# A change to a kernel

A Trainium2 kernel in raw Bass. Each change is traced through the code before it is run; then its result is given, and at the end why.

## The inputs

From the reference program:

~~~python
D_MODEL = 1024
BATCH = 1
SEQ = 512
DEPTH = 1
DEC_BATCH = 8
DEC_SEQ = 4
PAST_LEN = 1024
PAGE_SIZE = 128
NSA_HEADS = 8
NSA_KV = 2
HEAD_DIM = 64
NSA_GROUP = NSA_HEADS // NSA_KV
NSA_W = NSA_HEADS * HEAD_DIM
CMP_STRIDE = 16
CMP_LEN = 2 * CMP_STRIDE
CMP_HID = 128
SEL_BLK = 64
SEL_TOPK = 16
WINDOW = 512
Q_BLOCK = 64
ROPE_THETA = 500000.0
ROPE_DIM = HEAD_DIM // 4
HG_HEADS = 4
HG_DK = 128
HG_DV = 128
HG_W = HG_HEADS * HG_DV
HG_CHUNK = 32
MIX_W = NSA_W + HG_W
MEM_LEN = 256
CA_HEADS = 4
CA_HD = D_MODEL // CA_HEADS
FFN_HID = -(-8 * D_MODEL // (3 * 256)) * 256
IN_SIZES = [NSA_W, 3 * NSA_HEADS] + [NSA_KV * HEAD_DIM] * 6 + [HG_W] * 4
N_IN = sum(IN_SIZES)
EPS = 1e-6
FORCE_SCORE = 1e4
NEG = -1e30
kernel_name = "hymba_nsa_hgrn2_decoder_step"
~~~

The reference program's inputs, by name, type and shape:

~~~text
x_prompt: float32 [1, 512, 1024]
x_sample: float32 [8, 4, 1024]
cache_cmp_k: float32 [1, 80, 128, 2, 64]
cache_cmp_v: float32 [1, 80, 128, 2, 64]
cache_sel_k: float32 [1, 80, 128, 2, 64]
cache_sel_v: float32 [1, 80, 128, 2, 64]
cache_win_k: float32 [1, 8, 512, 2, 64]
cache_win_v: float32 [1, 8, 512, 2, 64]
state_hgrn: float32 [1, 8, 4, 128, 128]
cache_mem_k: float32 [1, 8, 256, 4, 256]
cache_mem_v: float32 [1, 8, 256, 4, 256]
page_table: int32 [8, 8]
mem_prompt: float32 [1, 256, 1024]
norm_mix: float32 [1, 1024]
w_in: float32 [1, 1024, 3352]
cmp_pe_k: float32 [1, 32, 64]
cmp_w1_k: float32 [1, 2048, 128]
cmp_w2_k: float32 [1, 128, 64]
cmp_pe_v: float32 [1, 32, 64]
cmp_w1_v: float32 [1, 2048, 128]
cmp_w2_v: float32 [1, 128, 64]
nsa_out_norm: float32 [1, 512]
hg_lb_logits: float32 [2, 512]
hg_out_norm: float32 [1, 512]
w_out: float32 [1, 1024, 1024]
norm_ca: float32 [1, 1024]
norm_mem: float32 [1, 1024]
ca_wq: float32 [1, 1024, 1024]
ca_wk: float32 [1, 1024, 1024]
ca_wv: float32 [1, 1024, 1024]
ca_wo: float32 [1, 1024, 1024]
norm_ffn: float32 [1, 1024]
ffn_w_gate: float32 [1, 1024, 2816]
ffn_w_up: float32 [1, 1024, 2816]
ffn_w_down: float32 [1, 2816, 1024]
final_norm: float32 [1024]
~~~

## The kernel

This version passes the check below. Parts that the changes do not touch are left out, as marked.

~~~python
from contextlib import ExitStack
import numpy as np
import concourse.bass as bass
from concourse import mybir
F32 = mybir.dt.float32
F32R = mybir.dt.float32r
I32 = mybir.dt.int32
ALU = mybir.AluOpType
ACT = mybir.ActivationFunctionType
AX = mybir.AxisListType.X
P = 128
DM = 1024
KT = DM // P
SEQ = 512
DB, DS = 8, 4
NSMP = DB * DS
TOK = SEQ + NSMP
HALF = TOK // 2
QT = SEQ // P
# ... lines 20 to 22 left out
NH, NG, HD = 8, 2, 64
NR = NH // NG
GW = NG * HD
# ... lines 26 to 28 left out
WIN = 512
CHID = 128
HH, HK = 4, 128
MEM = 256
CH, CD = 4, 256
# ... lines 34 to 43 left out
C_Q, C_G, C_CK, C_SK, C_WK, C_HQ, C_HF, C_HI, C_HG = 0, 512, 536, 792, 1048, 1304, 1816, 2328, 2840
# ... lines 45 to 48 left out
ROWV = 88
V_MIX, V_CA, V_MEM, V_FFN, V_FIN, V_NSA, V_HG, V_LB, V_PEK, V_PEV = 0, 8, 16, 24, 32, 40, 44, 48, 56, 72
def constants():
    f = np.float32
    rows = np.arange(P)
# ... lines 54 to 80 left out
    grp = b4 * 8 + (rows % 32 // 16) * 4 + t4
    parts["gsum"] = grp[:, None] == grp[None, :]
    parts["jidx"] = np.tile(np.arange(16), (P, 1))
    parts["isg"] = np.stack([rows % 32 // 16 == 0, rows % 32 // 16 == 1], 1)
    parts["page_row"] = rows[:, None] % PROWS
    parts["bsel"] = (rows[:, None] // DS == np.arange(DB)[None, :])
    at, cols = {}, []
    n = 0
    for k, v in parts.items():
        at[k] = (n, v.shape[1])
        n += v.shape[1]
# ... lines 92 to 98 stand in the diff
    return [8] if g4 == 2 else [4 * g4 + j for j in range(4)]
def plan():
    ring, last, chunks = [], {}, []
    splits, free, signalled = [], [], [0]
    def item(*n):
        ring.append(n)
    def chunk(*n):
        chunks.append(n)
    def used(*n):
        last[n] = len(ring) - 1
# ... lines 109 to 113 left out
    def by_feature(c, n):
        chunk(c, n)
        for m in range(2):
            item(c, 2 * n + m)
            half(c, n, m, key=(c, 2 * n + m))
# ... lines 119 to 192 left out
        half(c, 1, key=(c, "s"))
# ... lines 194 to 205 left out
    item("dS", 0)
    item("dS", 1)
    item("o", 0)
    for h in range(HH):
# ... lines 210 to 218 stand in the diff
            chunk(c, n)
            item(c, n)
            half(c, n, 0)
            half(c, n, 1, key=(c, n))
            if c == "wk" and n == 0:
# ... lines 224 to 227 left out
        for x in steps:
            for u in range(2):
                item("cx", x, u)
    for n in range(4):
# ... lines 232 to 237 stand in the diff
    item("cPT", 0)
    item("cO", 0)
    item("cS", 2)
    item("cPT", 1)
    item("cO", 1)
# ... lines 243 to 246 left out
    item("cO", 2)
# ... lines 248 to 267 left out
    hold = [("h",) + x for x in CGROUPS] + [("o", i, g) for i in range(QT) for g in range(NG)]
# ... lines 269 to 281 left out
def build(nc, a, out, cat):
    ring, hold, chunk_last, chunks, splits, split_free, raws, heads = plan()
    ctx = ExitStack()
    with ctx:
        sems = {}
        def sem(name):
            if name not in sems:
                sems[name] = ctx.enter_context(nc.semaphore(name))
            return sems[name]
        base = {}
        def sb(name, cols):
            base[name] = nc.sbuf_base
            return ctx.enter_context(nc.sbuf_tensor(name, [P, cols], F32))
        RING = [ctx.enter_context(nc.psum_tensor(f"ring{k}", [P, 1024], F32)) for k in range(3)]
        HOLD = ctx.enter_context(nc.psum_tensor("hold", [P, 1024], F32))
        psum_full = sem("psum_full")
        psum_free = [sem(f"psum_free{k}") for k in range(3)]
        hold_full, hold_free = sem("hold_full"), sem("hold_free")
        X = sb("x_res", KT * TOK)[:, :].rearrange("p (k t) -> p k t", k=KT)
        H = sb("h_norm", KT * TOK)[:, :].rearrange("p (k t) -> p k t", k=KT)
        MX = sb("mix", KT * TOK)[:, :].rearrange("p (k t) -> p k t", k=KT)
        W = sb("w_ring", WRING * WSLOT)[:, :].rearrange("p (s n) -> p s n", s=WRING)
        CST = sb("cst", sum(n for _, n in cat.values()))
        GV = sb("vectors", ROWV)
# ... lines 306 to 315 left out
        WH, WL = [ctx.enter_context(nc.sbuf_tensor(n, [P, 2048], F32R))[:, :].rearrange("p (s n) -> p s n", s=2)
# ... lines 317 to 319 left out
        def take(phase, n, first=None):
# ... lines 321 to 372 left out
        T = [None] + [take("hg", HH * n).rearrange("p (h n) -> p h n", h=HH)
# ... lines 374 to 411 left out
        OPH, OPL = [rounded(n, base[over], KT * TOK).rearrange("p (k t) -> p k t", k=KT)
                    for n, over in (("operand_hi", "h_norm"), ("operand_lo", "mix"))]
        MNH, MNL = [rounded(n, base["arena"] + 4 * at, 2048).rearrange("p (k n) -> p k n", k=KT)
# ... lines 415 to 432 left out
        scr_g = nc.dram_tensor("scr_gates", (NSMP, 24), F32, kind="Internal").ap()
        scr_o = nc.dram_tensor("scr_o", (NSMP, NSAW), F32, kind="Internal").ap()
        def wsl(name):
            n = chunks[name]
            return W[:, n % WRING, :], wload[n % WRING], 16 * (n // WRING + 1)
        wload = [sem(f"weights_in{k}") for k in range(WRING)]
        rgather = [sem(f"raw_gathered{k}") for k in range(2 * RAWS)]
        rload = [sem(f"raw_in{k}") for k in range(RAWS)]
        wkv_in = [sem(f"window_in{k}") for k in range(2 * RAWS)]
        cload = [sem(f"cross_in{k}") for k in range(6)]
        sload = [sem(f"state_in{k}") for k in range(HH)]
# ... lines 444 to 452 stand in the diff
            return name[0] != "c" or name[2] < 8
        def raw_slot(name):
            return raws[name] % RAWS if name[0] == "c" else name[2] + (RAWS if name[0] == "sv" else 0)
        def raw_count(name):
            same = [x for x in raws if raw_slot(x) == raw_slot(name) and gathered_tile(x) == gathered_tile(name)]
            return (rgather if gathered_tile(name) else rload)[raw_slot(name)], 16 * (same.index(name) + 1)
        def raw_free(e, name):
            kind, rd, b = name
            if kind == "c" or (kind, rd) == ("sk", 0):
# ... lines 462 to 483 left out
        def half_of(T, x, kk=KT, cols=P):
            return T[:, x % 2, 0:kk * cols].rearrange("p (k n) -> p k n", k=kk)
        def split_slot_free(e, x):
            if x < 2:
                return
            kind, what = split_free[x - 2]
# ... lines 490 to 493 left out
        class SplitsLo:
            def __init__(self, e, ops, first):
                self.e, self.ops, self.x = e, ops, first
            def upto(self, x):
                while self.x <= x:
                    w, kk, cols, _, _ = split_view(list(splits)[self.x])
                    self.e.wait_ge(sem("weights_hi"), self.x + 1)
                    self.ops.tensor_tensor(half_of(WL, self.x, kk, cols), w,
                                           half_of(WH, self.x, kk, cols).bitcast(F32), ALU.subtract).then_inc(
                                               sem("weights_lo"), 1)
# ... lines 504 to 508 left out
        def evac(e, key):
            e.wait_ge(psum_free[ring[key] % 3], ring[key] // 3 + 1)
        def slot(key):
            return RING[ring[key] % 3]
        def freed(key):
            return psum_free[ring[key] % 3]
        block = ctx.enter_context(nc.Block())
        @block.tensor
        def _(pe):
            mm, tr = nc.tensor.matmul, nc.tensor.transpose
            def open_item(key):
                i = ring[key]
                if i >= 3:
                    pe.wait_ge(psum_free[i % 3], i // 3)
                return RING[i % 3]
# ... lines 524 to 539 left out
            passes = ((0, 0), (0, 1), (1, 0))
# ... lines 541 to 544 left out
                    pe.wait_ge(sem("weights_lo"), x + 1)
# ... lines 546 to 567 left out
            def nothing(k):
# ... lines 569 to 571 left out
                pe.wait_ge(sem("weights_lo"), x + 1)
# ... lines 573 to 581 left out
            def feature_major(c, n, ready=nothing):
                for m in range(2):
                    ps = open_item((c, 2 * n + m))
                    split_product((c, n, m), ps, range(KT), OPH, OPL, ready if m == 0 else nothing,
                                  True, True).then_inc(psum_full, 1)
# ... lines 587 to 642 left out
            def cmp_transpose(kv, n):
# ... lines 644 to 646 left out
                rows = P if n < 8 else SEQ // 8
# ... lines 648 to 815 left out
            def selected_scores(rd):
# ... lines 817 to 819 left out
                for c in range(2):
                    for b in range(4):
                        rows = slice(32 * b, 32 * b + 32)
# ... lines 823 to 964 left out
            def hg_output(h):
# ... lines 966 to 978 left out
                mm(ps[:, 512:TOK], hi[0:NSMP, QT, hs], AS_[0:NSMP, h, :], start=False, stop=True,
                   skip_group_check=True).then_inc(psum_full, 1)
            def hg_sum(h):
                ps = open_item(("osum", h))
                pe.wait_ge(sem("o_squares"), h + 1)
                for hf in range(2):
                    last = mm(ps[:, hf * 512:hf * 512 + HALF], ones[:, :], hK[:, h, hf * HALF:(hf + 1) * HALF],
                              start=True, stop=True)
                last.then_inc(psum_full, 1)
            def sample_state(h):
                open_hold(("dSs", h))
                pe.wait_ge(sem("v_diag"), h + 1)
                for c in range(2):
                    last = mm(HOLD[:, c * 512:(c + 1) * 512], kltok[0:NSMP, h, QT, :],
                              Vbd[0:NSMP, h % 2, c * 512:(c + 1) * 512], start=True, stop=True)
                last.then_inc(hold_full, 1)
            hg_output(0)
# ... lines 996 to 1004 stand in the diff
                for k in range(4):
                    for m in range(2):
# ... lines 1007 to 1016 stand in the diff
            for c in ("wk", "wv"):
                for n in range(4):
                    ps = open_item((c, n))
                    for hf in range(2):
                        x = splits[(c, n, hf)]
                        pe.wait_ge(sem("weights_lo"), x + 1)
                        for m in range(2):
                            for k in range(KH):
                                for i, (pw, px) in enumerate(passes):
                                    last = mm(ps[:, m * 256:(m + 1) * 256],
# ... lines 1027 to 1030 left out
                        last.then_inc(psum_full if hf else sem("half_used"), 1)
# ... lines 1032 to 1054 left out
            def sample_scores(x):
# ... lines 1056 to 1066 left out
                last.then_inc(hold_full if x == 7 else sem("cross_keys_used"), 1)
# ... lines 1068 to 1135 left out
            for pair in ((0, 2), (4, 6), (1, 3), (5, 7)):
# ... lines 1137 to 1139 left out
                for hf in range(2):
                    for j in range(2):
                        for b in pair:
                            q = 32 * (b // 2)
                            last = mm(HOLD[q:q + 32, hf * 512:(hf + 1) * 512], yPT[:, j, b, :],
                                      cross_in("v", b)[0][:, j, hf * 512:(hf + 1) * 512], start=(b % 2 == 0 and j == 0),
                                      stop=(b % 2 == 1 and j == 1))
                last.then_inc(hold_full if b == DB - 1 else sem("cross_values_used"), 1)
            ps = open_item(("csO",))
            pe.wait_ge(hold_free, hold[("cO",)] + 1)
            for d in range(KT):
# ... lines 1151 to 1157 stand in the diff
            def hidden(k):
                pe.wait_ge(sem("hidden"), k + 1)
            for n in range(FT // 2):
                feature_major("ffg", n, normed(2) if n == 0 else nothing)
                feature_major("ffu", n)
            for n in range(4):
                ps2 = [open_item(("ffd", 2 * n)), open_item(("ffd", 2 * n + 1))]
                for kc in range(3):
                    for m in range(2):
                        split_product(("ffd", n, kc, m), ps2[m], range(8 * kc, min(8 * kc + 8, FT)), HIDH, HIDL,
                                      hidden if n == 0 and m == 0 else nothing, kc == 0, kc == 2).then_inc(
# ... lines 1169 to 1183 left out
            first = open_item(("y", 0))
# ... lines 1185 to 1189 left out
            final_rows(first, 0, (KT - 1,)).then_inc(psum_full, 1)
            for tt in range(1, QT + 1):
                final_rows(open_item(("y", tt)), tt, range(KT)).then_inc(psum_full, 1)
        class Steps:
            def __init__(self, e, name):
                self.e, self.s, self.n = e, sem(name), 0
            def __call__(self, ins):
                ins.then_inc(self.s, 1)
# ... lines 1198 to 1203 left out
        def p4(ps, cols=256):
            return ps[:, 0:4 * cols].rearrange("p (t n) -> p t n", t=4)
        @block.scalar
        def _(act):
            fn = nc.scalar.activation
            step = Steps(act, "act_step")
            COPY, EXP = ACT.Copy, ACT.Exp
# ... lines 1211 to 1213 left out
            def copy_out(key, out_, in_):
                full(act, key)
                fn(out_, in_, COPY).then_inc(freed(key), 1)
# ... lines 1217 to 1223 left out
            def split_to(x):
                while split_next[0] <= x:
                    y = split_next[0]
                    w, kk, cols, loaded, c = split_view(list(splits)[y])
                    act.wait_ge(loaded, c)
                    split_slot_free(act, y)
                    fn(half_of(WH, y, kk, cols), w, COPY).then_inc(sem("weights_hi"), 1)
                    split_next[0] += 1
# ... lines 1232 to 1319 left out
            def cmp_rows(x, j):
                kv, g4 = CGROUPS[x]
                rows = P if g4 < 2 else SEQ // 8
# ... lines 1323 to 1329 left out
                for g in range(NG):
                    for e in range(2):
                        ins = fn(dst[e * HD:(e + 1) * HD, :, g, :], from_[g * HD:(g + 1) * HD, :, e, :], COPY)
# ... lines 1333 to 1367 left out
            def exps(n):
# ... lines 1369 to 1371 left out
                for s in range(2):
                    at = (g * NR + r) * 3 + 1 + s
                    ins = fn(Pb[:, n % 2, s * 512:s * 512 + L], ps[:, s * 512:s * 512 + L], EXP,
# ... lines 1375 to 1429 left out
            def forget(h):
                key = ("hf", h)
                full(act, key)
                fn(two(hK[:, h, :]), halves(slot(key)), EXP, scale=-1.0).then_inc(freed(key), 1)
# ... lines 1434 to 1446 left out
            act.sem_inc(sem("nsa_squares"), 1)
            rsqrt(rs5[:, 0:QT], sm5[:, 0:QT])
            rsqrt(rs5[0:NSMP, QT:QT + 1], sm5[0:NSMP, QT:QT + 1])
            act.sem_inc(sem("act_phase"), 1)
# ... lines 1451 to 1462 left out
            for h in range(HH):
# ... lines 1464 to 1466 left out
                fn(two(hF[:, h, :]), halves(slot(key)), COPY).then_inc(freed(key), 1)
# ... lines 1468 to 1470 left out
            def mixed_hi(k):
                fn(OPH[:, k, :], MX[:, k, :], COPY).then_inc(sem("mixed_hi"), 1)
# ... lines 1473 to 1475 left out
            for h in range(HH):
                key = ("klT", h)
                full(act, key)
                step(fn(kltok[:, h, 0:QT, :], slot(key)[:, 0:512].rearrange("p (c n) -> p c n", c=4), COPY))
                fn(kltok[0:NSMP, h, QT, :], slot(key)[0:NSMP, 512:640], COPY).then_inc(freed(key), 1)
# ... lines 1481 to 1484 left out
            rsqrt(mrs, msm)
            def out_squares(h):
                key = ("o", h)
# ... lines 1488 to 1503 stand in the diff
            def mem_out(c, n):
                copy_out((c, n), (mst if c == "wk" else mv)[:, :, n * 256:(n + 1) * 256],
                         slot((c, n))[:, 0:512].rearrange("p (m n) -> p m n", m=2))
            split_to(WK + 3)
            mem_out("wk", 0)
            split_to(WK + 4)
            act.wait_ge(sem("dve_phase"), 2)
            act.wait_ge(sem("store_phase"), 1)
            rsqrt(RSTD[:, :], MEAN[:, :])
            split_to(WK + 5)
# ... lines 1514 to 1530 left out
            def cross_exps(i):
                key = ("cS", i)
                act.wait_ge(sem("cross_max"), i + 1)
                for h in range(CH):
                    x = 4 * (i % 2) + h
                    ins = fn(xP[:, i % 2, h * MEM:(h + 1) * MEM], slot(key)[:, h * MEM:(h + 1) * MEM], EXP,
                             bias=xnm[:, x:x + 1], scale=CSCALE, accum_out=xden[:, x:x + 1])
                    if h == CH - 1:
                        ins.then_inc(freed(key), 1)
# ... lines 1540 to 1570 left out
            for b2 in range(2):
                ins = fn(yPT[:, :, b2::2, 16 * b2:16 * b2 + 16],
                         slot(key)[:, 0:MEM].rearrange("p (j b c n) -> p j b c n", j=2, b=DB // 2, c=2)[:, :, :, b2, :],
                         COPY)
                if b2:
                    ins.then_inc(freed(key), 1)
                else:
# ... lines 1578 to 1600 stand in the diff
            for k in range(KT):
                act.wait_ge(sem("squares"), KT + k + 1)
                fn(OPH[:, k, :], X[:, k, :], COPY, scale=GV[:, V_FFN + k:V_FFN + k + 1]).then_inc(sem("normed_hi"), 1)
            rsqrt(RSTD[:, :], MEAN[:, :])
            act.wait_ge(sem("dve_phase"), 3)
            act.wait_ge(sem("store_phase"), 2)
            F0 = splits[("ffg", 0, 0)]
            for n in range(FT // 2):
# ... lines 1609 to 1614 left out
                for m in range(2):
# ... lines 1616 to 1618 left out
                    fn(HIDH[:, j, :], htmp, COPY).then_inc(sem("hidden_hi"), 1)
# ... lines 1620 to 1622 left out
            for tt in range(0, QT + 1, 2):
# ... lines 1624 to 1626 left out
                fn(ymid[0:n, tt, :], slot(key)[0:n, :], COPY, scale=rs5[0:n, tt:tt + 1]).then_inc(freed(key), 1)
        @block.vector
        def _(dve):
            v = nc.vector
            tt_, ts, stt, cp = v.tensor_tensor, v.tensor_scalar, v.scalar_tensor_tensor, v.tensor_copy
            step = Steps(dve, "dve_step")
            gain_at = [V_MIX, V_CA, V_FFN, V_FIN]
            def square(n, k):
# ... lines 1635 to 1639 left out
                if k == KT - 2:
                    dve.sem_inc(sem("square_sums"), 1)
# ... lines 1642 to 1649 left out
            def inverse_rms(key, n, width, scratch, beside=None):
                full(dve, key)
                if n == TOK:
                    ts(two(MEAN[:, :]), halves(slot(key)), 1.0 / width, EPS, ALU.mult, ALU.add).then_inc(freed(key), 1)
                else:
                    ts(MEAN[:, 0:n], slot(key)[:, 0:n], 1.0 / width, EPS, ALU.mult, ALU.add).then_inc(freed(key), 1)
                evac(dve, key)
                dve.sem_inc(sem("mean_in"), 1)
# ... lines 1658 to 1732 left out
            for rot in range(2):
                for r in range(NR):
                    evac(dve, ("qT", rot, r))
                src = qrT if rot else qT
# ... lines 1737 to 1742 left out
            def pe_column(kv):
# ... lines 1744 to 1748 left out
                src = GV[:, V_PEK + 16 * kv:V_PEK + 16 * kv + 16].rearrange("p (h e m) -> p h e m", h=2, e=2)
                dst = XKP.rearrange("p (m a s e) -> p a s e m", m=4, a=3, e=2)[:, 2, 0:2]
                for half in range(2):
                    ins = cp(dst[:, half], src[:, half])
# ... lines 1753 to 1780 left out
            for g in range(NG):
                ins = tt_(c4[:, g], ps4[:, g], bc(cst("cadd"), 1, NR), ALU.add)
# ... lines 1783 to 1867 left out
            def sample_scores(rd):
# ... lines 1869 to 1871 left out
                for q in range(2):
                    ins = tt_(sS[:, q * 512:(q + 1) * 512].rearrange("p (j k e) -> p j k e", j=4, k=16),
# ... lines 1874 to 1943 left out
            dve.sem_inc(sem("dve_phase"), 1)
# ... lines 1945 to 1979 left out
            def take_sample_scores():
# ... lines 1981 to 1984 left out
                for L in (1, 2):
# ... lines 1986 to 1991 left out
                    ins = v.copy_predicated(acc, m, data)
# ... lines 1993 to 2001 left out
            for L in range(1, 7):
# ... lines 2003 to 2006 left out
                if L == 1:
                    dve.sem_inc(sem("forget_used"), 1)
# ... lines 2009 to 2012 left out
            dve.sem_inc(sem("gates_ready"), 1)
            for f in range(4):
                key = ("nT", f)
                full(dve, key)
                ts(MX[:, f, :], slot(key)[:, 0:TOK], GV[:, V_NSA + f:V_NSA + f + 1], None,
                   ALU.mult).then_inc(freed(key), 1)
# ... lines 2019 to 2021 left out
            dve.sem_inc(sem("scores_done"), 1)
            def mixed_lo(k):
                dve.wait_ge(sem("mixed_hi"), k + 1)
                tt_(OPL[:, k, :], MX[:, k, :], OPH[:, k, :].bitcast(F32), ALU.subtract).then_inc(sem("mixed"), 1)
# ... lines 2026 to 2028 left out
            for p in range(2):
                key = ("dS", p)
                full(dve, key)
                for c in range(QT):
                    dve.wait_ge(sem("state_steps"), 8 * p + 2 * c)
                    for x in range(2):
                        h, at = 2 * p + x, (x * QT + c) * HK
                        if c:
                            ins = stt(Sst[:, h, c, :], Sst[:, h, c - 1, :], T[7][:, h, c:c + 1],
                                      slot(key)[:, at:at + HK], ALU.mult, ALU.add)
                        else:
                            ins = cp(Sst[:, h, 0, :], slot(key)[:, at:at + HK])
                        ins.then_inc(sem("state_steps"), 1)
                dve.wait_ge(sem("state_steps"), 8 * p + 8)
                dve.sem_inc(freed(key), 1)
            def out_taken(h):
                key = ("o", h)
                dve.wait_ge(sem("o_squares"), h + 1)
                stt(MX[:, 4 + h, :], slot(key)[:, 0:TOK], GV[:, V_HG + h:V_HG + h + 1], hG[:, h, :], ALU.mult,
                    ALU.mult).then_inc(freed(key), 1)
            def out_mean(h):
                key = ("osum", h)
                full(dve, key)
                ts(two(MN[h % 2]), halves(slot(key)), 1.0 / HK, EPS, ALU.mult, ALU.add).then_inc(freed(key), 1)
                evac(dve, key)
                dve.sem_inc(sem("mean_in"), 1)
            def out_scaled(h):
                refine(RS[h % 2], MN[h % 2], hsc)
                evac(dve, ("o", h))
                tt_(MX[:, 4 + h, :], MX[:, 4 + h, :], RS[h % 2], ALU.mult).then_inc(sem("hg_out"), 1)
            def state_new(h):
                dve.wait_ge(hold_full, hold[("dSs", h)] + 1)
                dve.wait_ge(sem("state_scaled"), h + 1)
                tt_(S0[:, h, :], S0[:, h, :], HOLD[:, :], ALU.add).then_inc(hold_free, 1)
                dve.wait_ge(hold_free, hold[("dSs", h)] + 1)
                dve.sem_inc(sem("state_new"), 1)
            dve.wait_ge(sem("mem_squares"), 2)
            step(ts(msm, mss, 1.0 / DM, EPS, ALU.mult, ALU.add))
            dve.sem_inc(sem("mean_in"), 1)
            out_taken(0)
            refine(mrs, msm, mtm)
            for m in range(2):
                ts(mst[:, m, :], mst[:, m, :], mrs[:, m:m + 1], None, ALU.mult).then_inc(sem("mem_scaled"), 1)
# ... lines 2072 to 2102 stand in the diff
                    full(dve, key)
                    tt_(two(X[:, m, :]), two(X[:, m, :]), halves(slot(key)), ALU.add).then_inc(freed(key), 1)
                    evac(dve, key)
                    square(n_norm, m)
# ... lines 2107 to 2112 stand in the diff
                        dve.wait_ge(sem("weights_lo"), WK)
                        mem_lo.upto(WK)
            mem_lo = SplitsLo(dve, v, WK)
            residual("wout", 1)
# ... lines 2117 to 2119 left out
            def keys_out(x, *parts):
                for u in parts:
# ... lines 2122 to 2125 left out
                    cp(KT4[2 * (x % 2) + u], slot(key)[:, :]).then_inc(freed(key), 1)
# ... lines 2127 to 2134 left out
            def cross_scaled(i):
# ... lines 2136 to 2139 left out
                tt_(xp, xp, bc(xden[:, x], 2, MEM), ALU.mult).then_inc(sem("cross_probs"), 1)
# ... lines 2141 to 2150 left out
            dve.sem_inc(sem("cross_diag"), 1)
# ... lines 2152 to 2165 left out
            dve.wait_ge(hold_full, hold[("cS",)] + 1)
            step(v.tensor_reduce(xmx[:, 0:1], HOLD[:, 0:MEM], AX, ALU.max))
            ts(msc[:, 0:1], xmx[:, 0:1], -CSCALE, None, ALU.mult).then_inc(sem("cross_smp_max"), 1)
            dve.wait_ge(hold_free, hold[("cS",)] + 1)
            step(v.reciprocal(msc[:, 1:2], msc[:, 1:2]))
            ts(yP, yP, msc[:, 1:2], None, ALU.mult).then_inc(sem("cross_smp"), 1)
# ... lines 2172 to 2178 stand in the diff
                dve.wait_ge(sem("normed_hi"), KT * 2 + k + 1)
                stt(OPL[:, k, :], X[:, k, :], GV[:, V_FFN + k:V_FFN + k + 1], OPH[:, k, :].bitcast(F32), ALU.mult,
                    ALU.subtract).then_inc(sem("normed"), 1)
            inverse_rms(("sum", 2), TOK, DM, SQ[2][:, 0, :])
            dve.wait_ge(sem("act_phase"), 2)
            dve.wait_ge(sem("store_phase"), 2)
            for n in range(FT // 2):
                for m in range(2):
# ... lines 2187 to 2189 left out
                    tt_(two(t), two(RSTD[:, :]), halves(slot(key)), ALU.mult).then_inc(freed(key), 1)
                    evac(dve, key)
                    dve.sem_inc(sem("gate_in"), 1)
# ... lines 2193 to 2195 left out
                for m in range(2):
# ... lines 2197 to 2203 left out
                    dve.sem_inc(freed(key), 1)
                    dve.wait_ge(sem("hidden_hi"), j + 1)
                    tt_(HIDL[:, j, :], htmp, HIDH[:, j, :].bitcast(F32), ALU.subtract).then_inc(sem("hidden"), 1)
# ... lines 2207 to 2213 left out
            dve.sem_inc(sem("mean_in"), 1)
            refine(rs5, sm5, t5)
            dve.sem_inc(sem("final_rstd"), 1)
            for tt in range(1, QT, 2):
                key = ("y", tt)
                full(dve, key)
                ts(ymid[:, tt, :], slot(key)[:, :], rs5[:, tt:tt + 1], None, ALU.mult).then_inc(freed(key), 1)
        @block.gpsimd
        def _(pool):
# ... lines 2223 to 2227 left out
            def gather(count):
                for name in gather_list[gathered[0]:gathered[0] + count]:
                    raw_free(pool, name)
                    if name[0] == "c":
                        src, b = a["cache_cmp_" + "kv"[name[1]]], name[2]
                    else:
                        src, b = a["cache_sel_" + name[0][1]], 4 * name[1] + name[2]
# ... lines 2235 to 2311 left out
            def state_scaled(h):
                full(pool, ("o", h))
                x = S0[:, h, :].rearrange("p (b e) -> p b e", b=DB)
                g.tensor_tensor(x, x, bc(T[2][:, h, SEQ // DS:TOK // DS], 2, HK), ALU.mult).then_inc(
                    sem("state_scaled"), 1)
            def state_out(h):
                pool.wait_ge(sem("state_new"), h + 1)
                g.dma_start(out["s_hgrn"][0, :, h].rearrange("b d e -> d b e"),
                            S0[:, h, :].rearrange("p (b e) -> p b e", b=DB)).then_inc(sem("hg_stored"), 16)
            for n in range(2):
                for b in range(DB):
                    rows = (WIN - DS) * GW
                    src = a["cache_win_" + "kv"[n]].rearrange("l b t g d -> (l b) (t g d)")[b, DS * GW:WIN * GW]
                    dst = out["s_win_" + "kv"[n]].rearrange("l b t g d -> (l b) (t g d)")[b, 0:rows]
                    g.dma_start(dst.rearrange("(a n) -> a n", a=16),
                                src.rearrange("(a n) -> a n", a=16)).then_inc(sem("win_out"), 16)
# ... lines 2328 to 2344 left out
            pool.sem_inc(sem("store_phase"), 1)
            pool.wait_ge(sem("dve_phase"), 2)
            g.memset(qbc.rearrange("p k b n -> p (k b n)"), 0.0).then_inc(sem("cross_cleared"), 1)
            for c, name, src in (("wk", "p_mem_k", mst), ("wv", "p_mem_v", mv)):
                if c == "wv":
                    pool.wait_ge(sem("weights_lo"), WQ)
# ... lines 2351 to 2354 left out
                g.dma_start(out[name].rearrange("l b (m p) h d -> p (l b m) (h d)", p=P), src).then_inc(
                    sem("mem_k_out" if c == "wk" else "mem_v_out"), 16)
# ... lines 2357 to 2362 left out
            pool.sem_inc(sem("store_phase"), 1)
            lo.upto(len(splits) - 1)
            pool.wait_ge(sem("win_out"), 16 * 2 * DB)
        @block.sync
        def _(sp):
            def cols(name, at, n):
                return a[name][0, :, at:at + n].rearrange("(k p) n -> p k n", p=P)
            src = {("cmp",): cols("w_in", C_CK, 256), ("sel",): cols("w_in", C_SK, 256),
                   ("win",): cols("w_in", C_WK, 256), ("gate",): cols("w_in", C_G, 24)}
            for n in range(2):
                src[(f"q{n}",)] = cols("w_in", C_Q + 256 * n, 256)
                src[(f"hi{n}",)] = cols("w_in", C_HI + 256 * n, 256)
                src[("w1", n)] = a["cmp_w1_" + "kv"[n]][0].rearrange("(k p) n -> p k n", p=P)
                for c, at in (("hf", C_HF), ("hq", C_HQ), ("hg", C_HG)):
                    src[(c, n)] = cols("w_in", at + 256 * n, 256)
            for n in range(4):
                for c, name in (("wout", "w_out"), ("wk", "ca_wk"), ("wv", "ca_wv"), ("wq", "ca_wq"), ("wo", "ca_wo")):
                    src[(c, n)] = cols(name, 256 * n, 256)
                for k in range(3):
# ... lines 2382 to 2387 stand in the diff
            order = list(chunks)
            def weights(name):
                n = chunks[name]
                if n >= WRING:
# ... lines 2392 to 2397 stand in the diff
                kk, w = s.shape[1], s.shape[2]
                dst, loaded, _ = wsl(name)
                sp.dma_start(dst[:, 0:kk * w].rearrange("p (k n) -> p k n", k=kk), s).then_inc(loaded, 16)
            def prompt_rows(kv):
                name = ("c", kv, 8)
                raw_free(sp, name)
                sp.wait_ge(sem("cmp_rows_out"), 32)
                sp.dma_start(RAW[0:SEQ // 8, raw_slot(name), :], out["p_cmp_" + "kv"[kv]].rearrange(
# ... lines 2406 to 2409 left out
            for tt in range(QT):
                sp.dma_start(XST[:, tt, :], a["x_prompt"][0, tt * P:(tt + 1) * P, :]).then_inc(sem(f"x_in{tt}"), 16)
                if tt == 0:
                    sp.dma_start(XST[0:NSMP, QT, :], a["x_sample"].rearrange("b t n -> (b t) n")).then_inc(
                        sem(f"x_in{QT}"), 16)
                    sp.dma_start(CST[:, 0:P], a["tables"][:, 0:P]).then_inc(sem("ident_in"), 16)
            for name, at, rows in (("norm_mix", V_MIX, 8), ("norm_ca", V_CA, 8), ("norm_mem", V_MEM, 8),
                                   ("norm_ffn", V_FFN, 8), ("nsa_out_norm", V_NSA, 4), ("hg_out_norm", V_HG, 4)):
                sp.dma_start(VECS[at:at + rows, :], a[name][0].rearrange("(k p) -> k p", p=P)).then_inc(sem("vec_in"), 16)
            sp.dma_start(VECS[V_FIN:V_FIN + 8, :], a["final_norm"].rearrange("(k p) -> k p", p=P)).then_inc(sem("vec_in"), 16)
            sp.dma_start(VECS[V_LB:V_LB + 8, :], a["hg_lb_logits"].rearrange("l (k p) -> (l k) p", p=P)).then_inc(
                sem("vec_in"), 16)
            for n in range(2):
                sp.dma_start(VECS[V_PEK + 16 * n:V_PEK + 16 * n + 16, :], a["cmp_pe_" + "kv"[n]][0].rearrange(
                    "(k t) d -> k (t d)", t=2)).then_inc(sem("vec_in"), 16)
                sp.dma_start(w2[:, n, :], a["cmp_w2_" + "kv"[n]][0]).then_inc(sem("w2_in"), 16)
            weights(order[0])
            sp.dma_start(CST[:, P:], a["tables"][:, P:]).then_inc(sem("cst_in"), 16)
# ... lines 2428 to 2439 left out
            sp.wait_ge(hold_full, hold[("o", QT - 1, 1)] + 1)
# ... lines 2441 to 2446 left out
            sp.wait_ge(hold_full, hold[("PV", 0)] + 1)
            for b in range(4):
                window_rows(1, 1, b)
            def state(h):
                sp.dma_start(S0[:, h, :].rearrange("p (b e) -> p b e", b=DB),
                             a["state_hgrn"][0, :, h].rearrange("b d e -> d b e")).then_inc(sload[h], 16)
            sp.wait_ge(sem("smp_o"), 2)
            for b in range(4, DB):
                sp.dma_start(scr_o[DS * b:DS * b + DS, :].rearrange("t (h d) -> h t d", h=NH),
                             oacc[32 * (b - 4):32 * (b - 4) + 32, 512:576]).then_inc(sem("smp_o_out1"), 16)
# ... lines 2457 to 2474 stand in the diff
            def cross(first, end):
# ... lines 2476 to 2485 stand in the diff
            cross(6, 10)
# ... lines 2487 to 2494 stand in the diff
                if tt < QT:
                    dst, n = out["y_prompt"][0, tt * P:(tt + 1) * P, :], P
                else:
                    dst, n = out["y_sample"].rearrange("b t n -> (b t) n"), NSMP
                sp.dma_start(dst, ymid[0:n, tt, :]).then_inc(sem("y_out"), 16)
            sp.wait_ge(sem("y_out"), 16 * (QT + 1))
_OUTS = [("y_prompt", (1, SEQ, DM)), ("y_sample", (DB, DS, DM))]
_OUTS += [(f"p_{k}_{x}", (1, 1, SEQ, NG, HD)) for k in ("cmp", "sel", "win") for x in "kv"]
_OUTS += [("p_hgrn", (1, 1, HH, HK, HK)), ("p_mem_k", (1, 1, MEM, CH, CD)), ("p_mem_v", (1, 1, MEM, CH, CD))]
_OUTS += [(f"s_{k}_{x}", (1, DB, DS, NG, HD)) for k in ("cmp", "sel") for x in "kv"]
# ... lines 2505 to 2521 left out
~~~

## The check

Each version is built for the chip and then run in the instruction-level simulator with its race detector on. The run must end, and the outputs must be finite and agree with the reference within bounds. A version can fail by a data race, a semaphore race, a deadlock, NaN or inf, wrong values, a read of memory that it has not written, or a refusal by the build. The simulator fills memory that was never written with NaN and refuses most reads of bytes that still belong to an earlier tile. The race detector takes semaphore waits and drains, with what follows from them, as order. Queue order serves between TensorE's matmuls and transposes, except in the row-tile case below; on another engine it does not order a compute instruction's write after an earlier compute instruction's read, whatever the distance. It also counts as data races, when nothing orders them, two engines on one PSUM bank and 32-partition quadrant, reads included; two matmuls from different row tiles of one tiling mode into one bank and quadrant; and two Pool instructions in which different Q7 cores both read or both write the same 16 partitions, the cores being counted from each operand's start partition. A wait on an engine's compute instruction covers its earlier compute instructions. Most reads of SBUF or PSUM bytes last written under another tensor's name are refused, padding included.

## Change 1, to the kernel above

~~~diff
--- before.py
+++ after.py
@@ -92,7 +92,7 @@
         cols.append(v.astype(f))
     return at, np.ascontiguousarray(np.concatenate(cols, 1), dtype=f)
 CLOADS = [("k", 0, 0), ("k", 2, 1), ("k", 4, 2), ("k", 6, 3), ("k", 1, 4), ("k", 3, 5), ("k", 5, 0), ("k", 7, 1),
-          ("v", 0, 2), ("v", 2, 3), ("v", 4, 4), ("v", 6, 5), ("v", 1, 0), ("v", 3, 1), ("v", 5, 2), ("v", 7, 3)]
+          ("v", 0, 2), ("v", 2, 3), ("v", 4, 4), ("v", 6, 5), ("v", 1, 0), ("v", 3, 1), ("v", 5, 2)]
 SMS_AT, IMP_AT = 22, 27
 CGROUPS = [(0, 2), (0, 0), (0, 1), (1, 2), (1, 0), (1, 1)]
 def group_tiles(kv, g4):
@@ -210,9 +210,10 @@
         if h + 1 < HH:
             item("o", h + 1)
         item("osum", h)
+    by_feature("wout", 0)
     for n in range(2):
         item("mT", n)
-    for n in range(4):
+    for n in range(1, 4):
         by_feature("wout", n)
     for c in ("wk", "wv"):
         for n in range(4):
@@ -232,6 +233,7 @@
         by_feature("wq", n)
         if n in (1, 2):
             keys(n - 1)
+    chunk("cv")
     item("cS", 0)
     item("cS", 1)
     keys(2, 3)
@@ -444,9 +446,14 @@
         def block_rows(x):
             return XKP if CGROUPS[x][1] == 2 else (XKA, XKB)[CGROUPS[x][1]]
         def cross_in(kind, b):
+            if (kind, b) == ("v", DB - 1):
+                w, loaded, c = wsl(("cv",))
+                return w.rearrange("p (j n) -> p j n", j=2), loaded, c
             x = [load[:2] for load in CLOADS].index((kind, b))
             k = CLOADS[x][2]
             return RC[k], cload[k], 16 * sum(load[2] == k for load in CLOADS[:x + 1])
+        def cross_rows(ps, h):
+            return ps[:, 2 * h * P:(2 * h + 2) * P].rearrange("p (k b h t) -> p k b h t", k=2, b=DB, h=CH)[:, :, :, h, :]
         def group_bank(x):
             return HOLD[:, x % 2 * 512:x % 2 * 512 + 512]
         def gathered_tile(name):
@@ -996,9 +1003,27 @@
             for h in range(HH):
                 if h + 1 < HH:
                     hg_output(h + 1)
-                if h == HH - 1:
-                    sample_state(0)
                 hg_sum(h)
+            sample_state(0)
+            def mixed(k):
+                pe.wait_ge(sem("mixed"), k + 1)
+            first = {}
+            for rows in (range(6), (6,), (7,)):
+                for m in range(2):
+                    x = splits[("wout", 0, m)]
+                    if rows[0] == 0:
+                        first[m] = open_item(("wout", m))
+                        pe.wait_ge(sem("weights_lo"), x + 1)
+                    for k in rows:
+                        mixed(k)
+                        for i, (pw, px) in enumerate(passes):
+                            for hf in range(2):
+                                last = mm(first[m][:, hf * 512:hf * 512 + HALF], half_of((WH, WL)[pw], x)[:, k, :],
+                                          (OPH, OPL)[px][:, k, hf * HALF:(hf + 1) * HALF],
+                                          start=(k == 0 and i == 0), stop=(k == KT - 1 and i == 2),
+                                          skip_group_check=True)
+                    if rows[0] == KT - 1:
+                        last.then_inc(psum_full, 1)
             pe.wait_ge(sem("mem_scaled"), 2)
             for n in range(2):
                 ps = open_item(("mT", n))
@@ -1007,10 +1032,9 @@
                         last = tr(ps[:, k * MEM + m * P:k * MEM + (m + 1) * P],
                                   mst[:, m, (4 * n + k) * P:(4 * n + k + 1) * P], ident)
                 last.then_inc(psum_full, 1)
-            def mixed(k):
-                pe.wait_ge(sem("mixed"), k + 1)
             for n in range(4):
-                feature_major("wout", n, mixed if n == 0 else nothing)
+                if n:
+                    feature_major("wout", n)
                 if n < HH - 1:
                     sample_state(n + 1)
             pe.wait_ge(sem("mem_normed"), 1)
@@ -1151,7 +1175,7 @@
                 last = tr(ps[:, d * P:(d + 1) * P], crow[:, d * P:(d + 1) * P], ident)
             last.then_inc(psum_full, 1)
             def crossed(k):
-                pe.wait_ge(sem("crossed"), k + 1)
+                pe.wait_ge(sem("crossed"), KT + k // 2 + 1)
             for n in range(4):
                 feature_major("wo", n, crossed if n == 0 else nothing)
             norm_sum(2)
@@ -1488,16 +1512,19 @@
                 full(act, key)
                 fn(hK[:, h, :], slot(key)[:, 0:TOK], ACT.Square).then_inc(sem("o_squares"), 1)
             out_squares(0)
+            out_squares(1)
             for h in range(HH):
-                if h + 1 < HH:
-                    out_squares(h + 1)
                 rsqrt(RS[h % 2], MN[h % 2])
+                if h + 2 < HH:
+                    out_squares(h + 2)
                 if h:
                     act.wait_ge(sem("hg_out"), h)
                     mixed_hi(3 + h)
             act.wait_ge(sem("hg_out"), HH)
             mixed_hi(3 + HH)
             for k in range(KT):
+                if k % 4 == 0:
+                    split_to(splits[("wout", 1, k // 4)])
                 full(act, ("mT", k // 4))
                 fn(MNH[:, k, :], slot(("mT", k // 4))[:, k % 4 * MEM:(k % 4 + 1) * MEM], COPY,
                    scale=GV[:, V_MEM + k:V_MEM + k + 1]).then_inc(sem("mem_hi"), 1)
@@ -1578,23 +1605,19 @@
                     step(ins)
             probs_out(3)
             weighed_out(3)
+            for i in range(QT):
+                evac(act, ("cO", i))
+            act.wait_ge(sem("cross_values_used"), 2)
+            for k in range(KT):
+                fn(OPH[:, k, 0:SEQ], MX[:, k, 0:SEQ], COPY).then_inc(sem("crossed_hi"), 1)
             act.wait_ge(hold_full, hold[("cO",)] + 1)
             fn(crow, HOLD[:, :], COPY).then_inc(hold_free, 1)
             key = ("csO",)
             full(act, key)
             for h in range(CH):
-                ins = fn(MX[:, 2 * h:2 * h + 2, SEQ:TOK].rearrange("p k (b t) -> p k b t", b=DB),
-                         slot(key)[:, 2 * h * P:(2 * h + 2) * P].rearrange("p (k b h t) -> p k b h t", k=2, b=DB,
-                                                                          h=CH)[:, :, :, h, :], COPY)
-                if h < CH - 1:
-                    step(ins)
-            ins.then_inc(freed(key), 1)
-            evac(act, key)
+                fn(OPH[:, 2 * h:2 * h + 2, SEQ:TOK].rearrange("p k (b t) -> p k b t", b=DB), cross_rows(slot(key), h),
+                   COPY).then_inc(sem("crossed_hi"), 1)
             act.wait_ge(hold_free, len(hold))
-            for i in range(QT):
-                evac(act, ("cO", i))
-            for k in range(KT):
-                fn(OPH[:, k, :], MX[:, k, :], COPY).then_inc(sem("crossed_hi"), 1)
             act.sem_inc(sem("act_phase"), 1)
             split_to(splits[("ffg", 0, 1)])
             full(act, ("wo", KT - 1))
@@ -2072,31 +2095,32 @@
             out_taken(1)
             out_mean(0)
             out_taken(2)
+            out_mean(1)
             out_scaled(0)
-            out_mean(1)
             out_taken(3)
+            out_mean(2)
             mixed_lo(4)
             out_scaled(1)
-            out_mean(2)
+            out_mean(3)
             mixed_lo(5)
             out_scaled(2)
-            out_mean(3)
             mixed_lo(6)
-            state_new(0)
             out_scaled(3)
             mixed_lo(7)
-            for k in range(KT):
-                dve.wait_ge(sem("mem_hi"), k // 2 * 2 + 2)
-                key = ("mT", k // 4)
-                ins = stt(MNL[:, k, :], slot(key)[:, k % 4 * MEM:(k % 4 + 1) * MEM], GV[:, V_MEM + k:V_MEM + k + 1],
-                          MNH[:, k, :].bitcast(F32), ALU.mult, ALU.subtract)
-                if k % 4 == 3:
-                    ins.then_inc(freed(key), 1)
-                    evac(dve, key)
-                else:
-                    step(ins)
-            dve.sem_inc(sem("mem_normed"), 1)
-            dve.sem_inc(sem("dve_phase"), 1)
+            state_new(0)
+            def memory_lo():
+                for k in range(KT):
+                    dve.wait_ge(sem("mem_hi"), k // 2 * 2 + 2)
+                    key = ("mT", k // 4)
+                    ins = stt(MNL[:, k, :], slot(key)[:, k % 4 * MEM:(k % 4 + 1) * MEM], GV[:, V_MEM + k:V_MEM + k + 1],
+                              MNH[:, k, :].bitcast(F32), ALU.mult, ALU.subtract)
+                    if k % 4 == 3:
+                        ins.then_inc(freed(key), 1)
+                        evac(dve, key)
+                    else:
+                        step(ins)
+                dve.sem_inc(sem("mem_normed"), 1)
+                dve.sem_inc(sem("dve_phase"), 1)
             def residual(name, n_norm):
                 for m in range(KT):
                     key = (name, m)
@@ -2107,6 +2131,8 @@
                     if name == "ffd":
                         ts(MX[:, m, :], X[:, m, :], GV[:, V_FIN + m:V_FIN + m + 1], None, ALU.mult).then_inc(
                             sem("final_in"), 1)
+                    if name == "wout" and m == 1:
+                        memory_lo()
                     if name == "wout" and m % 2 and m < 7:
                         state_new(m // 2 + 1)
                     if name == "wout" and m == 6:
@@ -2172,7 +2198,16 @@
             dve.wait_ge(sem("cross_smp"), 1)
             for k in range(KT):
                 dve.wait_ge(sem("crossed_hi"), k + 1)
-                tt_(OPL[:, k, :], MX[:, k, :], OPH[:, k, :].bitcast(F32), ALU.subtract).then_inc(sem("crossed"), 1)
+                tt_(OPL[:, k, 0:SEQ], MX[:, k, 0:SEQ], OPH[:, k, 0:SEQ].bitcast(F32),
+                    ALU.subtract).then_inc(sem("crossed"), 1)
+            key = ("csO",)
+            for h in range(CH):
+                dve.wait_ge(sem("crossed_hi"), KT + h + 1)
+                pair = [T_[:, 2 * h:2 * h + 2, SEQ:TOK].rearrange("p k (b t) -> p k b t", b=DB) for T_ in (OPL, OPH)]
+                ins = tt_(pair[0], cross_rows(slot(key), h), pair[1].bitcast(F32), ALU.subtract)
+                ins.then_inc(sem("crossed"), 1)
+            dve.wait_ge(sem("crossed"), KT + CH)
+            dve.sem_inc(freed(key), 1)
             residual("wo", 2)
             dve.sem_inc(sem("dve_phase"), 1)
             for k in range(KT):
@@ -2382,6 +2417,7 @@
                     r1 = min(1024 * (k + 1), FFN)
                     src[("ffd", n, k)] = a["ffn_w_down"][0, 1024 * k:r1, 256 * n:256 * n + 256].rearrange(
                         "(k p) n -> p k n", p=P)
+            src[("cv",)] = a["cache_mem_v"][0, DB - 1].rearrange("(p j) h d -> p j (h d)", j=2)
             for n in range(FT // 2):
                 src[("ffg", n)] = cols("ffn_w_gate", 256 * n, 256)
                 src[("ffu", n)] = cols("ffn_w_up", 256 * n, 256)
@@ -2392,6 +2428,8 @@
                     before_ = order[n - WRING]
                     if before_ in chunk_last:
                         sp.wait_ge(psum_full, chunk_last[before_] + 1)
+                    elif before_ == ("cv",):
+                        sp.wait_ge(hold_full, hold[("cO",)] + 1)
                     else:
                         sp.wait_ge(sem("weights_lo"), max(x for name_, x in splits.items() if name_[:-1] == before_) + 1)
                 s = src[name]
@@ -2457,18 +2495,18 @@
             sp.wait_ge(sem("smp_o_out0"), 16 * 4)
             sp.wait_ge(sem("smp_o_out1"), 16 * 4)
             sp.dma_start(otok[0:NSMP, QT, :], scr_o).then_inc(sem("smp_o_in"), 16)
+            for c in order[chunks[("hq", 1)]:chunks[("hi0",)]]:
+                weights(c)
             for e in ("act_phase", "dve_phase"):
                 sp.wait_ge(sem(e), 1)
             out_at = chunks[("wout", 0)]
-            for c in order[chunks[("hq", 1)]:chunks[("hi0",)]]:
-                weights(c)
             for h in range(HH):
                 state(h)
             for c in order[chunks[("hi0",)]:out_at + 2]:
                 weights(c)
             sp.wait_ge(sem("gates_ready"), 1)
             sp.dma_start(mst, a["mem_prompt"][0].rearrange("(m p) n -> p m n", p=P)).then_inc(sem("mem_in"), 16)
-            for c in order[out_at + 2:out_at + 6]:
+            for c in order[out_at + 2:out_at + 7]:
                 weights(c)
             sp.wait_ge(sem("dve_phase"), 2)
             sp.wait_ge(sem("store_phase"), 1)
@@ -2476,10 +2514,13 @@
                 for kind, b, k in CLOADS[first:end]:
                     sp.dma_start(RC[k], a["cache_mem_" + kind][0, b].rearrange(
                         "(p j) h d -> p j (h d)", j=2)).then_inc(cload[k], 16)
-            cross(0, 4)
             cross_at = chunks[("wo", 0)]
-            for c in order[out_at + 6:cross_at + 2]:
+            for c in order[out_at + 7:cross_at + 1]:
                 weights(c)
+                if c in (("wk", 3), ("wv", 1)):
+                    cross(0 if c[0] == "wk" else 1, 1 if c[0] == "wk" else 2)
+                elif c == ("wv", 3):
+                    cross(2, 4)
             full(sp, ("wq", 7))
             cross(4, 6)
             full(sp, ("cx", 3, 1))
@@ -2487,8 +2528,8 @@
             full(sp, ("cx", 7, 1))
             cross(10, 14)
             sp.wait_ge(sem("cross_values_used"), 1)
-            cross(14, 16)
-            for c in order[cross_at + 2:]:
+            cross(14, 15)
+            for c in order[cross_at + 1:]:
                 weights(c)
             for tt in range(QT + 1):
                 evac(sp, ("y", tt))
~~~

### Trace

1. Hunks in order.
   - `CLOADS` loses `("v", 7, 3)`.
   - `plan` puts `by_feature("wout", 0)` before `mT` and adds `chunk("cv")` after the wq chunks.
   - `cross_in("v", 7)` now returns a `w_ring` slot. `cross_rows` is a new view of columns 256h to 256h+255.
   - PE: `sample_state(0)` moves after all `hg_sum`. wout 0 runs in row groups 0-5, 6, 7 over two ring slots, before `mT`. `crossed(k)` waits for `KT + k // 2 + 1`.
   - ACT: `out_squares` runs two ahead; two `split_to` calls enter the `mT` loop; `crossed_hi` now has 8 prompt increments and 4 sample increments.
   - DVE: `out_mean` runs one ahead, `state_new(0)` is later, and `memory_lo` runs after residual m=1. The sample low parts are read straight from `("csO",)`.
   - SP: the hq1 weights precede the phase waits; a cv source and release are added; cross loads are spread out; the final cross load is `cross(14, 15)`.

2. Do the o/osum ring slots deadlock? With o0=a, the order is o1=a+1, osum0=a+2, o2=a+3, osum1=a+4, o3=a+5, osum2=a+6, osum3=a+7. o2 needs o0 freed (`out_taken(0)`). osum1 needs o1 freed (`out_taken(1)`, which needs `o_squares` 2, given up front). o3 needs osum0 freed (`out_mean(0)`). osum2 needs `out_taken(2)`, whose squares follow `rsqrt(RS[0])`, fed by `out_mean(0)`. osum3 needs `out_mean(1)`. `out_taken(3)` needs `o_squares` 4, after the second rsqrt, fed by `out_mean(1)`, which already stands before it. No cycle closes.

3. Is `RS[0]` or `MN[0]` overwritten too early? ACT's h=2 rsqrt follows the h=1 `act.wait_ge(sem("hg_out"), h)`, so `out_scaled(0)` has finished reading `RS[0]`. h=3 likewise follows `hg_out` 2. `out_mean(2)` writes `MN[0]` after `refine` of head 0. The body of `refine` is left out; nothing printed shows its `MN` read pending at that point. No fault is established.

4. wout 0 on PE. Items w, w+1 are the two halves; mT0=w+2, mT1=w+3. Each `hf` fills its own bank (272 of 512 columns), with start only at k=0, i=0 and stop at k=7, i=2. Each m has its own slot, so no open accumulation group loses its bits. The final pass increments `psum_full` for m=0 and then m=1, in ring order. mT1 needs w freed, which DVE does in residual m=0, before `memory_lo`. wout item 2 needs w+1 freed, done in residual m=1. `state_new(0)` comes before the residual, and `sample_state(0)` is issued before wout. `state_new(1)` follows `memory_lo`, and PE issues `sample_state(1)` after both mT items.

5. Splits. At k=0 and k=4 ACT splits wout 1 halves 0 and 1. Their slots come free with wout items 0 and 1, which need `mixed` up to 8. ACT has already issued `mixed_hi(7)`. No cycle.

6. `memory_lo` waits for `k // 2 * 2 + 2`: each k covers 256 fp32, so two k values share a 2 KiB bank. The wait lets ACT finish both reads of the bank before DVE reads it. `mT` is therefore separated by bank.

7. cv. The source is [128, 2, 1024], so kk*w = 2048 elements. A wq chunk also takes 8*256 = 2048, and w1 takes 16*128. `WSLOT` is left out; 2048 fits everything printed. The `loaded` semaphore and count come from `wsl`. The slot's next load waits for `hold_full` of `("cO",)`, incremented by the last matmul of pair (5, 7), which reads b=7. This closes the reuse.

8. Cross loads. `cross(0,1)`, `(1,2)`, `(2,4)` all follow `dve_phase` 2 and `store_phase` 1, and precede wq in SP order. `("v",5,2)` refills `RC[2]` after `cross_values_used` 1, that is after v0 was read. The hq1 load already preceded the state loads, and only pure waits moved behind it. Its slot keeps its own release wait in `weights`. These close.

9. Crossed prompt part. ACT writes `OPH[:, k, 0:SEQ]` (increments 1 to 8) and DVE waits for k+1 before writing `OPL` over `MX`. The sample columns of both operands are written under `OPH` and `OPL` before PE reads them: PE's k=0 needs `crossed` 9, k=7 needs 12, and DVE produces 8+4. The counts match.

10. Crossed sample part. ACT issues four copies with no wait between them:
   `fn(OPH[:, 2 * h:2 * h + 2, SEQ:TOK]..., cross_rows(slot(key), h), COPY).then_inc(sem("crossed_hi"), 1)`.
   DVE does `dve.wait_ge(sem("crossed_hi"), KT + h + 1)` and then a `tt_` reading `cross_rows(slot(key), h)`.
   Could both engines be in one bank? h=0 is columns 0-255 and h=1 is columns 256-511. Both lie in the slot's first 2 KiB bank, which holds 512 fp32. h=2 and h=3 share the second bank.

11. Timeline. ACT's h=0 copy completes and `crossed_hi` becomes 9, so DVE starts on columns 0-255 across all 128 partitions. ACT's next instruction is the h=1 copy of columns 256-511, same bank, same quadrants. DVE's h=0 wait is 9, not 10, and ACT never waits for `crossed` before h=1. Neither read is ordered against the other. The same holds for h=2 (wait 11) against ACT's h=3. For h=1 (wait 10) DVE reads bank 0 while ACT is in bank 1, which is clean.

12. Does another wait supply the order? DVE's earlier loop waits only up to 8. The later `dve.wait_ge(sem("crossed"), KT + CH)` stands after the reads. `freed(key)` is raised after everything and guards only reuse. The printed lines are complete here. The Trainium skill's PSUM page says that ScalarE and VectorE reading one bank and quadrant at once raise `PSUM_COLLISION`, even at disjoint columns and even read against read. The check counts it as a data race.

13. Weighing. The ring, split, state and cv paths close on printed lines, apart from hidden helpers. The certain fault is the unordered pair in `("csO",)`: ACT h=1 with DVE h=0, and ACT h=3 with DVE h=2. The wait is per head, where the bank holds two heads. The race detector is expected to report a PSUM bank conflict there, with values otherwise plausible.

Verdict before the run: it fails with a data race (chance of passing: 5 in 100).

### Result

The version failed with a data race.

~~~text
PsumBankConflict: PSUM bank conflict (core 0): DVE READ(ring0) and the earlier Activation READ(ring0) both use PSUM bank 0, partitions 0-31, and nothing orders them: the earlier instruction is Activation instruction #486 and engine DVE is only synchronized with Activation instructions through #485.
Prior Instruction I-10047 : ACT Activation out=[dt.float32r@operand_hi_52_set+1600:[[4352, 128], [544, 2], [1, 32]]] in=[dt.float32@ring0_set+260:[[1024, 128], [16, 16], [1, 4]], 0, 1, 0] func=ActivationFunctionType.Copy  update:S[crossed_hi]++1
Current Instruction I-11777 : DVE TensorTensor wait:S[crossed_hi]>=9 out=[dt.float32r@operand_lo_53_set+512:[[4352, 128], [544, 2], [1, 32]]] in=[dt.float32@ring0_set:[[1024, 128], [16, 16], [1, 4]], dt.float32@operand_hi_52_set+512:[[4352, 128], [544, 2], [1, 32]]] op=AluOpType.subtract  update:S[crossed]++1
~~~

## Trying a fix

Steps 10 and 11 found this. Activation #486 at ring0_set+260 is h=1 (256 plus 4 for h); the DVE read at ring0_set is h=0, waiting only for crossed_hi 9, hence synchronized through #485. The wait must cover both heads of a bank, h=2 and h=3 included.

~~~diff
--- before.py
+++ after.py
@@ -2203,5 +2203,5 @@
             key = ("csO",)
             for h in range(CH):
-                dve.wait_ge(sem("crossed_hi"), KT + h + 1)
+                dve.wait_ge(sem("crossed_hi"), KT + h // 2 * 2 + 2)
                 pair = [T_[:, 2 * h:2 * h + 2, SEQ:TOK].rearrange("p k (b t) -> p k b t", b=DB) for T_ in (OPL, OPH)]
                 ins = tt_(pair[0], cross_rows(slot(key), h), pair[1].bitcast(F32), ALU.subtract)
~~~

The waits become 10, 10, 12, 12, so both ACT reads of a bank finish before DVE enters it, while ACT's later copies use the other bank. ACT waits for no DVE result between the four copies, so no cycle arises, and the total of 12 is unchanged. What remains is a second fault that the first hid, likely in the left-out memory layout or in the later wo loads. Chance of passing: 85 in 100.

The patched version passed the check.

The run confirms the forecast: with waits of 10, 10, 12 and 12 the check passes, and the second fault that the forecast allowed for did not appear; the patched version was not run on a chip. The patch cures the fault. It gives up only the overlap of DVE's first head in a bank with ACT's second; DVE on one bank beside ACT on the other remains, and the rest of the change stands.

## Why change 1 failed

The deciding rule is the check's own and that of the Trainium skill's PSUM page: two engines may not be in one bank and quadrant at once, reads against reads and disjoint columns included. Before the change ACT alone read this slot, and DVE read `MX` after `crossed_hi`. The page reports `PSUM_COLLISION` and wrong read data on trn2, so on a chip reads that overlap can return wrong data and end the run with an error.

The trace in hindsight. The trace's prediction was right. Steps 10 to 12 decided it and hold: two heads per bank, a wait that counts one head, and no other wait that orders the reads.

The recount agrees: waits 9, 10, 11, 12 in the failing version; ring positions a to a+7; `crossed` 9 for k=0 and 12 for k=7, with 8 + 4 increments.

Step 3 rested partly on the hidden body of `refine`, step 7 on the hidden `WSLOT`, and step 5 on the hidden end of `split_slot_free`. The patched version keeps all of those lines, so its pass settles these doubts for the check, though not for a chip. The second pair named in step 11, h=2 against h=3, is ordered by the same repaired wait.

To carry over. When a change lets a second engine read a PSUM slot piece by piece behind the first, check that every access of the first engine to that 2 KiB bank and quadrant, not only the one to the piece to be read, is ordered before or after the second engine's access, even if both only read.
